# A change to a kernel

A Trainium2 kernel in raw Bass. Each change is traced through the code before it is run; then its result is given, and at the end why.

## The inputs

From the reference program:

~~~python
D_MODEL = 1024
BATCH = 1
SEQ = 256
DEPTH = 1
MLA_HEADS = 8
Q_LORA_RANK = 256
KV_LORA_RANK = 128
QK_NOPE_DIM = 64
QK_ROPE_DIM = 32
V_HEAD_DIM = 64
MLA_SCALE = (QK_NOPE_DIM + QK_ROPE_DIM) ** -0.5
Q_BLOCK = 128
RET_HEADS = 8
RET_HEAD_DIM = 64
RET_CHUNK = 128
D_MIX = MLA_HEADS * V_HEAD_DIM + RET_HEADS * RET_HEAD_DIM
D_FF = 2816
ROPE_THETA = 10000.0
EPS = 1e-6
IN_SIZES = (Q_LORA_RANK, KV_LORA_RANK, QK_ROPE_DIM,
            RET_HEADS * RET_HEAD_DIM, RET_HEADS * RET_HEAD_DIM,
            RET_HEADS * RET_HEAD_DIM, RET_HEADS * RET_HEAD_DIM)
D_IN = sum(IN_SIZES)
SPLIT_POINTS = tuple(int(s) for s in np.cumsum(IN_SIZES)[:-1])
DA_HEADS = 4
DA_HEAD_DIM = 64
DA_V_DIM = 2 * DA_HEAD_DIM
DA_QK_WIDTH = DA_HEADS * 2 * DA_HEAD_DIM
DA_WIDTH = DA_HEADS * DA_V_DIM
HB_HEADS = 4
HB_HEAD_DIM = 64
HB_WIDTH = HB_HEADS * HB_HEAD_DIM
MAX_NEG_LOGIT = 80.0
GC_HEADS = 4
GC_KEY_DIM = 32
GC_VAL_DIM = 64
GC_KEY_WIDTH = GC_HEADS * GC_KEY_DIM
GC_GATE_RANK = 16
def setup_inputs(seed=0):
    out = dict(first_inputs(seed))
    for name, value in second_inputs(seed + 1).items():
        if name != "x":
            out[name + "_2"] = value
    return out
def setup_inputs(seed=0):
    import zlib
    import numpy as np
    out = dict(_drawn_inputs(seed))
    spreads = {}
    factors = {'ffn1_norm': 5.267,
     'mix_norm': 3.255,
     'q_norm': 8.0,
     'kv_norm': 8.0,
     'ffn2_norm': 7.475,
     'final_norm': 2.731,
     'norm_mix_g_2': 3.759,
     'diff_subln_g_2': 51.918,
     'hgrn_norm_g_2': 8.0,
     'gla_gate_w2_2': 3.125,
     'gla_gate_b_2': 8.0,
     'gla_norm_g_2': 8.0,
     'norm_mlp_g_2': 8.0}
    for name, (base, spread) in spreads.items():
        noise = np.random.default_rng([zlib.crc32(name.encode()), seed]).standard_normal(out[name].shape)
        drawn = base * np.exp(spread * noise) if base else spread * noise
        out[name] = __import__('jax').numpy.asarray(drawn.astype(out[name].dtype))
    for name, factor in factors.items():
        out[name] = (out[name] * factor).astype(out[name].dtype)
    return out
~~~

## The kernel

This version passes the check below. Parts that the changes do not touch are left out, as marked.

~~~python
from contextlib import ExitStack
import numpy as np
import concourse.bass as bass
from concourse import mybir
F32 = mybir.dt.float32
F32R = mybir.dt.float32r
I32 = mybir.dt.int32
U8 = mybir.dt.uint8
ALU = mybir.AluOpType
ACT = mybir.ActivationFunctionType
AX = mybir.AxisListType
P = 128
S = 256
M = S // P
D = 1024
KD = D // P
# ... lines 17 to 25 left out
H = 8
# ... lines 27 to 30 left out
HD = 64
# ... lines 32 to 36 left out
DH = 4
NMOD = 6
LR = 16
LAM_INIT = 0.8 - 0.6 * float(np.exp(-0.3 * 0))
# ... lines 41 to 44 left out
U_UKV = U_UQ + 1
U_O = U_UKV + 1
U_F2 = U_O + 4
U_IN2 = U_F2 + U_FFN
U_LR = U_IN2 + 8
U_ATT = U_LR + 1
U_GATES = U_ATT + 6
U_UP = U_GATES + 12
U_OUT = U_UP + 4
# ... lines 54 to 65 stand in the diff
HEAD_ORDER = (0, 1, 2, 3, 4, 5, 6, 7)
def head_place(hh):
    if hh < DH:
        return (0, 2, 1, 3)[hh], 0, hh // 2, 64 * (hh % 2), 64
    return hh - DH, 1, 2, 32 * (hh - DH), 32
def build(nc, a, out):
    with ExitStack() as ctx:
# ... lines 73 to 77 left out
        def sb(name, shape, dt=F32):
            t = at(name, shape, dt, top[0])
            top[0] += (size(shape, dt) + 31) // 32 * 32
            return t
# ... lines 82 to 85 left out
        xT_hi = sb("xT_hi", [P, KD, S], F32R)
        xT_lo = sb("xT_lo", [P, KD, S], F32R)
# ... lines 88 to 99 left out
        akT = at("akT", [P, DH, S], F32, norm_row_at)
# ... lines 101 to 104 left out
        rows = sb("rows", [NROW, P])
        cols = sb("cols", [P, NROW])
# ... lines 107 to 110 left out
        lgd = sb("lgd", [P, 2, H])
        lgt = sb("lgt", [P, 2, H])
# ... lines 113 to 115 left out
        lb1 = sb("lb1", [P, 2, 2])
        lbt = sb("lbt", [P, 2, 2])
        lamp = sb("lamp", [P, 4, 64])
# ... lines 119 to 125 stand in the diff
        ss = sb("ss", [P, 2, 2, M])
        tot = sb("tot", [P, 2, M])
        rms = sb("rms", [P, M])
# ... lines 129 to 136 left out
        rowsum = sb("rowsum", [P, M, H])
        rinv = sb("rinv", [P, M, H])
        gsum = sb("gsum", [P, M, H])
        gvar = sb("gvar", [P, M, H])
        grms = sb("grms", [P, M, H])
        grstd = sb("grstd", [P, M, H])
# ... lines 143 to 157 left out
        kT = place("kT", [QK, H, S], 0)
        qf = place("qf", [P, M, H * QK], 8)
        mix_a = place("mix_a", [P, M, 512], 8)
        kf = place("kf", [P, M, H * QK], 14)
        v1 = place("v1", [P, M, H * VD], 20)
        rv = place("rv", [P, M, H * HD], 24)
        sgr = place("sgr", [P, M, H * HD], 28)
        mix_r = place("mix_r", [P, M, 512], 32)
        rqkT = place("rqkT", [P, 2, 4, S], 36)
        qT = place("qT", [QK, H, S], 36)
# ... lines 168 to 184 left out
        aqT = place("aqT", [P, DH, S], 83)
# ... lines 186 to 203 left out
        merged = place("merged", [P, M, D], 24)
# ... lines 205 to 211 left out
        def sig(name):
            if name not in named:
                named[name] = ctx.enter_context(nc.semaphore(name))
            return named[name]
# ... lines 216 to 219 left out
        def width(c):
            return {U_IN + 6: 4 * C0, U_IN + 7: 4 * C0, U_UQ: 2 * H * QK, U_UKV: D, U_LR: KD * P}.get(c, UC)
# ... lines 222 to 229 left out
        w_uq, w_ukv, w_o = blocks_of(a["w_uq"]), blocks_of(a["w_ukv"]), blocks_of(a["w_o"])
        w_ups = [blocks_of(a["w_up_a_2"]), blocks_of(a["w_up_b_2"]), blocks_of(a["w_up_c_2"])]
        w_out, w_1, w_2 = blocks_of(a["w_out_2"]), blocks_of(a["mlp_w1_2"]), blocks_of(a["mlp_w2_2"])
# ... lines 233 to 235 left out
        def _(sp):
            def load(c, pieces, i=0):
                if c >= RAW or not isinstance(i, int):
                    sp.wait_ge(lo_ready, c + 4 * i - RAW + 1)
                for dst, src in pieces:
                    sp.dma_start(dst, src).then_inc(landed[c % RAW], 16)
# ... lines 242 to 244 left out
            def kind_b(c, w, k0, n=D):
                s = slot(raw, c, 2, n)
                return [(s[:, j, :], w[:, k0 + j, 0:n]) for j in (0, 1)]
# ... lines 248 to 252 left out
            def ffn(f, u0):
                def chunk_loads(i, with_ada):
                    for w, c in ((w_gate[f], u0), (w_up[f], u0 + 2)):
                        for half in range(2):
                            k0 = 4 * half if with_ada else K_HALVES[f][half]
                            load(c + half, kind_a(c + half, w, k0, 512 * i), i)
# ... lines 259 to 265 left out
                for half in range(2):
                    c = u0 + 4 * NFULL + half
                    s = slot(raw, c, 4, 512)
                    load(c, [(s[:, :, 256 * n:256 * n + 256], w[f][:, 4 * half:4 * half + 4, 512 * NFULL:FF])
                             for n, w in enumerate((w_gate, w_up))])
                for d in range(KF // 2):
                    c = u0 + 4 * NFULL + 2 + d
                    load(c, kind_b(c, w_down[f], 2 * d))
# ... lines 274 to 280 left out
            sp.dma_start(pos_i[R_POS:R_POS + M, :], a["positions"].rearrange("b (m p) -> (b m) p", p=P))\
                .then_inc(sig("pos_in"), 16)
            sp.dma_start(x[:, :, :], a["x"].rearrange("b (m p) d -> p (b m) d", p=P)).then_inc(sig("x_in"), 16)
            def spread(dst, src, done="spread_in"):
                sp.dma_start(dst, src.partition_broadcast(P)).then_inc(sig(done), 16)
# ... lines 286 to 291 left out
            def spreads():
                spread(inv[:, :], a["inv_freq"][0, :])
                spread(lgd[:, 0, :], a["ret_decay_fwd"][0, :])
                spread(lgd[:, 1, :], a["ret_decay_bwd"][0, :])
# ... lines 296 to 302 stand in the diff
            spread(gt_row[:, 1, :], a["ada_b_2"][0, 5 * D:6 * D], "gains_in")
            for j, (n, col) in enumerate([(512, C0), (512, C0 + 512), (512, C0 + 1024), (C0, 0), (512, C0 + 1536)]):
                for half in range(2):
                    c = U_IN + 2 * j + half
                    load(c, kind_a(c, w_in, K_HALVES[1][half], col, n))
            load(U_UQ, kind_b(U_UQ, w_uq, 0, H * QK))
# ... lines 309 to 315 stand in the diff
                    c = U_IN2 + 2 * j + half if j < 4 else U_ATT + 2 * (j - 4) + half
                    load(c, kind_a(c, w_in2, 4 * half, 512 * ((j + 3) % 7)))
                if j == 3:
                    s = slot(raw, U_LR, KD, P)
                    load(U_LR, [(s[:, k:k + 4, :], w_in2[:, k:k + 4, C_LR:C_LR + P]) for k in (0, 4)])
            for j in range(6):
                for half in range(2):
                    c = U_GATES + 2 * j + half
                    load(c, kind_a(c, w_in2, 4 * half, C_LR + 2 * LR + 512 * j))
# ... lines 325 to 331 stand in the diff
                for job in range(2):
                    for half in range(2):
                        c = U_W1 + 2 * job + half
                        load(c, kind_a(c, w_1, 4 * half, 1024 * i + 512 * job), i)
            for d in range(KF2 // 2):
                load(U_W2 + d, kind_b(U_W2 + d, w_2, 2 * d))
# ... lines 338 to 341 left out
        def _(pe):
# ... lines 343 to 346 left out
            def unit_a(c, pair, k0, first, last, n=512, i=0):
                pe.wait_ge(lo_ready, c + 4 * i + 1)
                hi, lo = slot(w_hi, c, 4, n), slot(w_lo, c, 4, n)
                for m in range(M):
                    for j in range(4):
                        k = k0 + j
                        mm = three(pj[:, 2 * pair + m, 0:n], xT_hi[:, k, m * P:(m + 1) * P],
                                   xT_lo[:, k, m * P:(m + 1) * P], hi[:, j, :], lo[:, j, :],
                                   first and j == 0, last and j == 3)
                mm.then_inc(unit_done, 1)
            def job(c, pair, n=512, halves=K_HALVES[0], t=None):
                if t is not None:
                    pe.wait_ge(sig("xT_lo"), KD * t + 4)
                unit_a(c, pair, halves[0], True, False, n)
                if t is not None:
                    pe.wait_ge(sig("xT_lo"), KD * t + KD)
                unit_a(c + 1, pair, halves[1], False, True, n)
            def unit_b(c, hi_T, lo_T, k0, first, last, free=None, nk=2, n=512):
                pe.wait_ge(lo_ready, c + 1)
                hi, lo = slot(w_hi, c, nk, 2 * n), slot(w_lo, c, nk, 2 * n)
                for h in (1, 0):
                    if free:
                        free(h)
                    for m in range(M):
                        for j in range(nk):
                            k = k0 + j
                            mm = three(pj[:, 2 * h + m, 0:n], hi_T[:, k, m * P:(m + 1) * P],
                                       lo_T[:, k, m * P:(m + 1) * P], hi[:, j, h * n:(h + 1) * n],
                                       lo[:, j, h * n:(h + 1) * n], first and j == 0, last and j == nk - 1)
                    if h == 1 and last:
                        mm.then_inc(sig("half1"), 1)
                mm.then_inc(unit_done, 1)
            def turn(src, banks=range(4)):
                for b in banks:
                    for kk_ in range(2):
                        for m in range(M):
                            mm = pe.transpose(aux[:, b, kk_ * S + m * P:kk_ * S + (m + 1) * P],
                                              src(2 * b + kk_, m), ident[:, :])
                    mm.then_inc(sig("turned"), 1)
            def ffn(f, u0, t_x):
# ... lines 387 to 394 left out
                def chunk_of(i, first):
# ... lines 396 to 398 left out
                    else:
                        pe.wait_ge(sig("xT_lo"), KD * t_x + 4)
# ... lines 401 to 403 left out
                    else:
                        pe.wait_ge(sig("xT_lo"), KD * t_x + KD)
# ... lines 406 to 447 left out
            pe.transpose(pj[:, 0, 0:NROW], rows[:, :], ident[0:NROW, 0:NROW]).then_inc(sig("cols_turned"), 1)
# ... lines 449 to 475 left out
            def ret_values(h):
# ... lines 477 to 479 left out
                for m in range(M):
                    for jt in range(M):
                        mm = pe.matmul(aux[:, 2 + m, h * HD:(h + 1) * HD], rpT[:, h % 2, jt, m * P:(m + 1) * P],
                                       rv[:, jt, h * HD:(h + 1) * HD], start=(jt == 0), stop=(jt == 1))
                mm.then_inc(sig("ret_valued"), 1)
            def ret_step(s):
                if s < H:
# ... lines 487 to 514 left out
            unit_b(U_UQ, cT_hi, cT_lo, 0, True, True, r_g_read, n=384)
# ... lines 516 to 520 left out
            unit_b(U_UKV, cT_hi, cT_lo, 2, True, True, nk=1)
# ... lines 522 to 535 left out
            pe.wait_ge(sig("rpT_ready"), H)
# ... lines 537 to 564 left out
            for s in range(H + 2):
                if s < H:
                    mla_scores(s)
                if 1 <= s <= H:
# ... lines 569 to 576 stand in the diff
            pe.wait_ge(sig("x_ready"), 3)
            turn(lambda k, m: x[:, m, k * P:(k + 1) * P], (2, 3))
            pe.wait_ge(sig("x_ready"), 4)
            turn(lambda k, m: x[:, m, k * P:(k + 1) * P], (0, 1))
            ffn(1, U_F2, 3)
            pe.wait_ge(sig("xn_ready"), 1)
            turn(lambda k, m: xn[:, m, k * P:(k + 1) * P])
# ... lines 584 to 601 left out
            for k in range(KD):
                mm = three(aux[:, 0, 0:S], hi[:, k, :], lo[:, k, :], xT_hi[:, k, :], xT_lo[:, k, :],
                           k == 0, k == KD - 1)
            mm.then_inc(unit_done, 1)
            c = U_ATT
# ... lines 607 to 665 left out
            def rec_values():
                pe.wait_ge(sig("far_ready"), 1)
                for hh in HEAD_ORDER:
                    bank, kind, g, r, kd = head_place(hh)
                    for m in range(M):
                        col = kind * S + m * P
                        dst = aux[:, 2 + m, hh * HD:(hh + 1) * HD]
                        pe.matmul(dst, near[:, bank, col:col + P], v2[:, m, hh * HD:(hh + 1) * HD],
                                  start=True, stop=False)
                        mm = pe.matmul(dst, far[:, bank, col:col + P], v2[:, 1 - m, hh * HD:(hh + 1) * HD],
                                       start=False, stop=True)
                mm.then_inc(sig("rec_valued"), 1)
            def gate_unit(s):
# ... lines 679 to 685 left out
                unit_a(U_GATES + s, (j + 1) % 2, 4 * (s % 2), s % 2 == 0, s % 2 == 1)
# ... lines 687 to 700 left out
            assert 12 - LEVELS == DH - 1
            pe.wait_ge(sig("omix_ready"), 1)
            pe.wait_ge(sig("biased"), DH)
            turn(lambda k, m: omix_r[:, m, k * P:(k + 1) * P], (0, 1))
            pe.wait_ge(sig("gates_raw"), 6)
            def branch_free(n):
                def free(h):
                    if n:
                        pe.wait_ge(sig("branch_read"), 2 * n - 1 if h else 2 * n)
                return free
            pe.wait_ge(sig("xT_lo"), 5 * KD + 2)
            unit_b(U_UP, xT_hi, xT_lo, 0, True, True)
            diff_turn(DH - 1)
            diff_values(DH - 2)
            diff_values(DH - 1)
            pe.wait_ge(sig("xT_lo"), 5 * KD + 4)
            unit_b(U_UP + 1, xT_hi, xT_lo, 2, True, True, branch_free(1))
            pe.wait_ge(sig("omix_ready"), 2)
            turn(lambda k, m: omix_a[:, m, (k - 4) * P:(k - 3) * P], (2, 3))
            pe.wait_ge(sig("xT_lo"), 5 * KD + 6)
# ... lines 721 to 731 stand in the diff
                pe.wait_ge(sig("sq_ready"), n + 2 * i)
                for j in range(4):
                    for m in range(M):
# ... lines 735 to 737 left out
            def mlp_jobs(i, first):
                for par in range(2):
                    c = U_W1 + 2 * par
                    prev = not (first and par == 0)
                    if not prev:
                        pe.wait_ge(sig("xT_lo"), 7 * KD + 4)
                    unit_a(c, par, 0, True, False, i=i)
                    if not prev:
                        pe.wait_ge(sig("xT_lo"), 8 * KD)
# ... lines 747 to 752 left out
            for d in range(KF2 // 2):
# ... lines 754 to 759 left out
                unit_b(U_W2 + d, hT_hi, hT_lo, 2 * d, d == 0, d == KF2 // 2 - 1,
                       (lambda h: pe.wait_ge(sig("sq_ready"), KF2 // 4)) if d == 0 else None)
        @block.scalar
        def _(act):
            steps = [0]
            def step(ins):
                steps[0] += 1
                ins.then_inc(sig("act_step"), 1)
            def settle():
                act.wait_ge(sig("act_step"), steps[0])
            def split(c, i=0):
                act.wait_ge(landed[c % RAW], 32 * (c // RAW + 1) + 32 * i)
                if c >= SPLIT or not isinstance(i, int):
                    act.wait_ge(unit_done, c + 4 * i - SPLIT + 1)
                n = width(c)
                act.activation(w_hi[:, c % SPLIT, 0:n], raw[:, c % RAW, 0:n], ACT.Copy).then_inc(hi_ready, 1)
            def operand(t, gain=None, bias=None, order=(0, 1, 2, 3), start=0):
                for n, b in enumerate(order, start):
                    act.wait_ge(sig("turned"), 4 * t + n + 1)
                    for k in (2 * b, 2 * b + 1):
                        src, dst = aux[:, b, (k % 2) * S:(k % 2 + 1) * S], xT_hi[:, k, :]
                        if bias is not None:
                            ins = act.activation(dst, src, ACT.Identity, bias=bias[:, k:k + 1], scale=gain[:, k:k + 1])
                        elif gain is not None:
                            ins = act.activation(dst, src, ACT.Copy, scale=gain[:, k:k + 1])
                        else:
                            ins = act.activation(dst, src, ACT.Copy)
                        ins.then_inc(sig("xT_hi"), 1)
# ... lines 788 to 792 left out
            def root(n, src, dst=rms):
                act.wait_ge(sig("ss_ready"), n + 1)
                act.activation(dst[:, :], src, ACT.Sqrt, bias=eps[:, 0:1], scale=1.0 / D)\
# ... lines 796 to 802 left out
            def load_sqrt():
                act.activation(root_of_one[:, :], one[:, :], ACT.Sqrt)
# ... lines 805 to 811 left out
            def ffn(f, u0, t_stats, between=None):
                n = (NFULL + 1) * f
                def silu(i, cols=512):
                    for m in range(M):
                        ins = act.activation(chunk[:, 0, m, 0:cols], pj[:, m, 0:cols], ACT.Silu,
                                             scale=rstd[:, m:m + 1])
# ... lines 818 to 854 left out
            act.activation(cond[:, :], cols[:, R_C:R_C + KD], ACT.Silu).then_inc(sig("cond_ready"), 1)
# ... lines 856 to 862 left out
            def logs():
# ... lines 864 to 868 left out
                act.activation(lgt[:, :, :], lgt[:, :, :], ACT.Ln, bias=one[:, 0:1]).then_inc(sig("logs_out"), 1)
            ffn(0, U_F1, 0, (sines, logs))
            split(U_IN)
            operand(1, cols[:, R_MIX:R_MIX + KD], order=(2, 3, 0, 1))
# ... lines 873 to 886 left out
            for m in range(M):
                ins = act.activation(rv[:, m, :], pj[:, m, :], ACT.Copy, scale=rstd[:, m:m + 1])
# ... lines 889 to 894 left out
            for m in range(M):
                ins = act.activation(p0[:, m, :], pj[:, 2 + m, 0:C0], ACT.Copy, scale=rstd[:, m:m + 1])
# ... lines 897 to 903 left out
            step(act.activation(crms[:, :, 0], cs[:, :, 0], ACT.Sqrt, bias=eps[:, 0:1], scale=1.0 / QR))
            act.activation(crms[:, :, 1], cs[:, :, 1], ACT.Sqrt, bias=eps[:, 0:1], scale=1.0 / KVR)\
# ... lines 906 to 909 left out
            for k in range(3):
                act.activation(cT_hi[:, k, :], pj[:, 2 + k // 2, (k % 2) * S:(k % 2 + 1) * S], ACT.Copy,
                               scale=cols[:, R_Q + k:R_Q + k + 1]).then_inc(sig("cT_hi"), 1)
# ... lines 913 to 916 left out
            for m in range(M):
                ins = act.activation(sgr[:, m, :], pj[:, m, :], ACT.Silu, scale=rstd[:, m:m + 1])
# ... lines 919 to 923 left out
            for m in range(M):
                ins = act.activation(qf[:, m, :].rearrange("p (h n) -> p h n", h=2), pj[:, m:4:2, 0:384], ACT.Copy,
                                    scale=crstd[:, m, 0:1])
# ... lines 927 to 929 left out
            split(U_O)
            act.wait_ge(unit_done, U_O)
            for m in range(M):
# ... lines 933 to 935 left out
                ins = act.activation(kdst, src[:, :, :, 0:NOPE], ACT.Copy, scale=crstd[:, m, 1:2])
                ins = act.activation(vdst, src[:, :, :, NOPE:P], ACT.Copy, scale=crstd[:, m, 1:2])
            ins.then_inc(sig("kv_ready"), 1)
            split(U_O + 1)
# ... lines 940 to 944 left out
            act.activation(tmp_r[:, :, :, :].rearrange("p a m s -> p (a m s)"),
                           mix_r[:, :, :].rearrange("p m n -> p (m n)"), ACT.Square).then_inc(sig("gn_square"), 1)
            act.wait_ge(sig("gvar_ready"), 1)
            act.activation(grms[:, :, :], gvar[:, :, :], ACT.Sqrt, bias=eps[:, 0:1], scale=1.0 / HD)\
                .then_inc(sig("grms_ready"), 1)
            for h in range(H):
                act.wait_ge(sig("mla_max"), h + 1)
                if h >= 2:
                    act.wait_ge(sig("prob_turned"), h - 1)
                for m in range(M):
# ... lines 955 to 961 stand in the diff
            operand(3, cols[:, R_G2:R_G2 + KD], order=(2, 3, 0, 1))
            ffn(1, U_F2, 2)
# ... lines 964 to 980 left out
            act.activation(rms2[:, :, :], ms[:, :, :], ACT.Sqrt).then_inc(sig("rms_ready"), 1)
            operand(4, scale_m[:, :], modc[:, 0, :])
# ... lines 983 to 985 left out
            def softplus(g):
                act.wait_ge(sig("abs_z"), 1 if g.start == 0 else 2)
                step(act.activation(ee[:, :, g, :], ee[:, :, g, :], ACT.Exp, scale=-1.0))
                settle()
                act.activation(ee[:, :, g, :], ee[:, :, g, :], ACT.Ln, bias=one[:, 0:1])\
# ... lines 991 to 1011 left out
            split(U_ATT)
# ... lines 1013 to 1020 left out
            act.activation(ee[:, :, 0:2, :], ee[:, :, 0:2, :], ACT.Ln, bias=one[:, 0:1]).then_inc(sig("lb_log"), 1)
            split(U_ATT + 1)
            act.activation(lrT[:, :], aux[0:2 * LR, 0, 0:S], ACT.Copy).then_inc(sig("lrT_ready"), 1)
            split(U_ATT + 2)
            act.wait_ge(sig("gla_z"), 1)
            for d in range(2):
                ins = act.activation(zz[:, d, 2, :], aux[:, 1, d * S:(d + 1) * S], ACT.Identity,
                                    bias=cols[:, R_GB + d:R_GB + d + 1])
            ins.then_inc(sig("gla_z_read"), 1)
            def diff_exp(h):
                act.wait_ge(sig("diff_max"), h + 1)
                for j in range(2):
                    for m in range(M):
                        ins = act.activation(dmap[:, j, m, :], dmap[:, j, m, :], ACT.Exp, bias=dl[:, j, m:m + 1],
# ... lines 1035 to 1066 left out
            split(U_ATT + 3)
# ... lines 1068 to 1070 left out
            split(U_ATT + 4)
            split(U_ATT + 5)
            stage(chunk[:, 1, :, :], 1, 0, 512).then_inc(sig("staged"), 1)
            for lvl in range(1, LEVELS):
                level_exps(lvl)
                split(U_GATES + lvl - 1)
# ... lines 1077 to 1080 left out
            split(U_GATES + 8)
# ... lines 1082 to 1085 left out
            split(U_GATES + 9)
            gates_copy(3)
            split(U_GATES + 10)
            diff_exp(0)
            act.wait_ge(sig("rec_valued"), 1)
# ... lines 1091 to 1120 stand in the diff
            diff_out(3)
            act.wait_ge(sig("oa_copied"), DH)
            act.activation(sq_a[:, :, :], omix_a[:, :, :], ACT.Square).then_inc(sig("head_square"), 1)
# ... lines 1124 to 1135 stand in the diff
            split(U_W1)
            stats_by_half(4, 7)
            operand(7, scale_f[:, :], modc[:, 3, :])
# ... lines 1139 to 1171 left out
        def _(dve):
            steps = [0]
            def step(ins):
                steps[0] += 1
                ins.then_inc(sig("dve_step"), 1)
            def settle():
                dve.wait_ge(sig("dve_step"), steps[0])
            def split(c, i=0):
                dve.wait_ge(hi_ready, c + 4 * i + 1)
                n = width(c)
                dve.tensor_tensor(w_lo[:, c % SPLIT, 0:n], raw[:, c % RAW, 0:n],
                                  w_hi[:, c % SPLIT, 0:n].bitcast(F32), ALU.subtract).then_inc(lo_ready, 1)
            def operand(t, gain=None, bias=None, order=(0, 1, 2, 3), start=0):
                n = 2 * start
                for b in order:
                    for k in (2 * b, 2 * b + 1):
                        n += 1
                        src = aux[:, b, (k % 2) * S:(k % 2 + 1) * S]
                        hi, dst = xT_hi[:, k, :].bitcast(F32), xT_lo[:, k, :]
                        dve.wait_ge(sig("xT_hi"), KD * t + (n + 1) // 2 * 2)
                        if bias is not None:
                            if n > 2:
                                dve.wait_ge(sig("xT_lo"), KD * t + n - 2)
                            step(dve.tensor_scalar(biased[:, k % 2, :], src, gain[:, k:k + 1], bias[:, k:k + 1],
                                                   ALU.mult, ALU.add))
                            settle()
                            ins = dve.tensor_tensor(dst, biased[:, k % 2, :], hi, ALU.subtract)
                        else:
                            if gain is not None:
                                ins = dve.scalar_tensor_tensor(dst, src, gain[:, k:k + 1], hi, ALU.mult, ALU.subtract)
                            else:
                                ins = dve.tensor_tensor(dst, src, hi, ALU.subtract)
                        ins.then_inc(sig("xT_lo"), 1)
# ... lines 1205 to 1221 left out
            def modulation():
                dve.wait_ge(sig("mod_sum"), 1)
                for g in (0, 3):
                    ins = dve.tensor_tensor(modc[:, g:g + 2, :].rearrange("p g k -> p (g k)"),
                                            aux[:, 2, KD * g:KD * (g + 2)],
                                            cols[:, R_ADAB + KD * g:R_ADAB + KD * (g + 2)], ALU.add)
                step(ins)
                settle()
                for dst, g, r in ((scale_m, 1, R_GM2), (scale_f, 4, R_GF2)):
                    dve.scalar_tensor_tensor(dst[:, :], modc[:, g, :], 1.0, cols[:, r:r + KD], ALU.add, ALU.mult)
# ... lines 1232 to 1236 left out
            def ffn(f, u0, t_stats, between=None):
                n = (NFULL + 1) * f
                def product(i, cols=512, c0=0, pair=1):
                    dve.wait_ge(sig("silu_done"), n + i)
                    for m in range(M):
                        ins = dve.scalar_tensor_tensor(chunk[:, 1, m, 0:cols], pj[:, 2 * pair + m, c0:c0 + cols],
                                                       rstd[:, m:m + 1], chunk[:, 0, m, 0:cols], ALU.mult, ALU.mult)
# ... lines 1244 to 1294 left out
            dve.tensor_copy(rows[R_POS:R_POS + M, :], pos_i[R_POS:R_POS + M, :]).then_inc(sig("pos_row"), 1)
            dve.wait_ge(sig("cols_turned"), 1)
            dve.tensor_copy(cols[:, :], pj[:, 0, 0:NROW]).then_inc(sig("cols_ready"), 1)
# ... lines 1298 to 1304 stand in the diff
                step(ins)
                settle()
                step(dve.tensor_scalar(turns[:, 0, :, :], ang[:, 0, :, :], 1 / TURN, None, ALU.mult))
# ... lines 1308 to 1321 left out
            def logs():
                dve.scalar_tensor_tensor(lgt[:, :, :], lgd[:, :, :], -1.0, lgd[:, :, :], ALU.mult, ALU.max)
                step(dve.tensor_tensor(lamt[:, :, :], lamp[:, 0:4:2, :], lamp[:, 1:4:2, :], ALU.mult))
                lb_cols = cols[:, R_LB:R_LB + 4].rearrange("p (d g) -> p d g", d=2)
                dve.tensor_tensor(lbt[:, :, :], lb_cols, lb_cols, ALU.subtract)
                settle()
                dve.tensor_reduce(lams[:, 0:2], lamt[:, :, :], AX.X, ALU.add).then_inc(sig("logs_in"), 1)
            def masks_and_bounds():
                dve.wait_ge(sig("ramps"), 1)
# ... lines 1331 to 1337 stand in the diff
                    dve.tensor_scalar(masks[:, lvl, :], idx_x[:, :], float(2 ** lvl), None, ALU.is_ge)
                dve.wait_ge(sig("logs_out"), 1)
                step(dve.scalar_tensor_tensor(lgd[:, :, :], lgd[:, :, :], 0.0, lgt[:, :, :], ALU.min, ALU.subtract))
                dve.scalar_tensor_tensor(lams[:, 2:3], lams[:, 1:2], -LAM_INIT, lams[:, 0:1], ALU.add, ALU.subtract)
# ... lines 1342 to 1352 left out
            operand(1, cols[:, R_MIX:R_MIX + KD], order=(2, 3, 0, 1))
# ... lines 1354 to 1371 left out
            def rotate_ret(n):
                src = pj[:, 2 * n:2 * n + 2, :]
                s4 = src.rearrange("p m (h n) -> p m h n", n=HD)
                o4 = rqk[:, n, :, :].rearrange("p m (h n) -> p m h n", n=HD)
                def heads(t):
                    return t.unsqueeze(2).to_broadcast([P, M, H, 32])
# ... lines 1378 to 1386 left out
            def decayed(h):
# ... lines 1388 to 1391 left out
                for jt in range(M):
                    ins_ = dve.scalar_tensor_tensor(rpT[:, h % 2, jt, :], aux[:, h % 2, jt * S:(jt + 1) * S],
                                                    HD ** -0.5, decay[:, h % 2, P * (1 - jt):P * (1 - jt) + S],
                                                    ALU.mult, ALU.mult)
                ins_.then_inc(sig("rpT_ready"), 1)
                if h + 2 < H:
                    dve.wait_ge(sig("rpT_ready"), h + 1)
                    decay_log(h + 2)
            def heads64(t):
                return t.unsqueeze(3).to_broadcast([P, M, H, HD])
            r4 = aux[:, 2:4, :].rearrange("p m (h n) -> p m h n", n=HD)
            mr4 = mix_r[:, :, :].rearrange("p m (h n) -> p m h n", n=HD)
            def centre():
                dve.wait_ge(sig("ret_valued"), H)
                dve.wait_ge(sig("q_rot"), 1)
                step(dve.tensor_reduce(gsum[:, :, :], r4, AX.X, ALU.add))
                settle()
                step(dve.tensor_scalar(gsum[:, :, :], gsum[:, :, :], -1.0 / HD, None, ALU.mult))
                settle()
                dve.tensor_tensor(mr4, r4, heads64(gsum[:, :, :]), ALU.add).then_inc(sig("centred"), 1)
# ... lines 1412 to 1432 left out
            step(rotate(k1, k2, k1, k2, trig[:, 0, :, 32:48], trig[:, 1, :, 32:48], mix_r[:, :, 0:16],
                        mix_r[:, :, 256:272]))
# ... lines 1435 to 1439 left out
            for k in range(3):
                dve.wait_ge(sig("cT_hi"), max(k + 1, 2))
                dve.scalar_tensor_tensor(cT_lo[:, k, :], pj[:, 2 + k // 2, (k % 2) * S:(k % 2 + 1) * S],
                                         cols[:, R_Q + k:R_Q + k + 1], cT_hi[:, k, :].bitcast(F32),
# ... lines 1444 to 1454 left out
            def mla_heads(t):
                return t.unsqueeze(2).to_broadcast([P, M, H, 16])
            def mla_temp(k):
                return mix_r[:, :, 256 * k:256 * k + 128].rearrange("p m (h n) -> p m h n", n=16)
# ... lines 1459 to 1462 left out
            split(U_O)
            split(U_O + 1)
            dve.wait_ge(sig("kv_ready"), 1)
            dve.tensor_copy(kf[:, :, :].rearrange("p m (h n) -> p m h n", n=QK)[:, :, :, NOPE:QK],
                            p0[:, :, QR + KVR:C0].unsqueeze(2).to_broadcast([P, M, H, ROPE]))\
# ... lines 1468 to 1473 left out
            dve.tensor_reduce(gvar[:, :, :].rearrange("p m h -> p (m h)"),
                              tmp_r[:, :, :, :].rearrange("p a m s -> p (a m s)").rearrange("p (x n) -> p x n", n=HD),
# ... lines 1476 to 1486 left out
            for s in range(H + 1):
                if s < H:
# ... lines 1489 to 1491 left out
                if s == 1:
                    dve.wait_ge(sig("grms_ready"), 1)
                    dve.wait_ge(sig("centred"), 1)
                    step(dve.reciprocal(grstd[:, :, :], grms[:, :, :]))
                    settle()
                    step(dve.tensor_tensor(mr4, mr4, heads64(grstd[:, :, :]), ALU.mult))
# ... lines 1498 to 1510 stand in the diff
            residual(4, U_O + 3, 1.0)
            operand(3, cols[:, R_G2:R_G2 + KD], order=(2, 3, 0, 1))
# ... lines 1513 to 1515 left out
            def gained(h):
                dve.wait_ge(sig("x_ready"), 5 + (h == 0))
                cols_h = slice(512 * h, 512 * h + 512)
                dve.tensor_tensor(xn[:, :, cols_h], x[:, :, cols_h],
                                  norm_row[:, cols_h].unsqueeze(1).to_broadcast([P, M, 512]), ALU.mult)\
# ... lines 1521 to 1550 left out
            operand(4, scale_m[:, :], modc[:, 0, :])
# ... lines 1552 to 1559 left out
            dve.tensor_scalar(qt[:, 0:2, :], qt[:, 0:2, :], HD ** -0.5, None, ALU.mult).then_inc(sig("turned_read"), 1)
# ... lines 1561 to 1566 left out
            dve.scalar_tensor_tensor(ee[:, :, 0:2, :], zz[:, :, 0:2, :], -1.0, zz[:, :, 0:2, :], ALU.mult, ALU.max)\
                .then_inc(sig("abs_z"), 1)
            split(U_LR)
# ... lines 1570 to 1580 stand in the diff
                    ins = dve.tensor_tensor(dst[:, d, 0:2, :], dst[:, d, 0:2, :],
                                            by[:, d, :].unsqueeze(2).to_broadcast([P, 2, S]), ALU.mult)
                if last:
# ... lines 1584 to 1594 left out
            split(U_ATT + 1)
            dve.wait_ge(sig("lb_log"), 1)
            step(dve.tensor_tensor(ll[:, :, 0:2, :], ll[:, :, 0:2, :], ee[:, :, 0:2, :], ALU.add))
            split(U_ATT + 2)
# ... lines 1599 to 1601 left out
            split(U_ATT + 3)
# ... lines 1603 to 1607 left out
            split(U_ATT + 4)
            dve.wait_ge(sig("blocks_turned"), 4)
            dve.tensor_scalar(aqT[:, :, :].rearrange("p h s -> p (h s)"), banks(2), HD ** -0.5, None, ALU.mult)\
                .then_inc(sig("turned_read"), 1)
            split(U_ATT + 5)
# ... lines 1613 to 1619 stand in the diff
                dve.scalar_tensor_tensor(dmap[:, :, :, :].rearrange("p j m s -> p j (m s)"),
                                         dist[:, :, :].rearrange("p m s -> p (m s)").unsqueeze(1)
                                         .to_broadcast([P, 2, M * S]),
                                         -(2.0 ** (-8.0 * (h + 1) / DH)), aux[:, 0:2, :], ALU.mult, ALU.add)\
                    .then_inc(sig("biased"), 1)
# ... lines 1625 to 1630 stand in the diff
                step(dve.tensor_scalar(dr[:, 1, :], dr[:, 1, :], lams[:, 2:3], None, ALU.mult))
                for m in range(M):
                    step(dve.tensor_scalar(dmap[:, 0, m, :], dmap[:, 0, m, :], dr[:, 0, m:m + 1], None, ALU.mult))
                settle()
                for m in range(M):
                    ins_ = dve.scalar_tensor_tensor(dmap[:, 0, m, :], dmap[:, 1, m, :], dr[:, 1, m:m + 1],
                                                    dmap[:, 0, m, :], ALU.mult, ALU.add)
                ins_.then_inc(sig("diff_w"), 1)
            def read_level(n):
# ... lines 1640 to 1642 left out
                else:
                    dve.wait_ge(sig("level_read"), n)
                    ins_ = dve.copy_predicated(near[:, :, :].rearrange("p b (x t) -> p (b x) t", t=P),
                                               masks[:, n - 1, :].unsqueeze(1).to_broadcast([P, 16, P]),
# ... lines 1647 to 1651 left out
            for lvl in range(1, LEVELS):
# ... lines 1653 to 1660 left out
                split(U_GATES + lvl - 1)
                read_level(lvl - 1)
            split(U_GATES + 8)
            for n in range(2):
                v = og[:, :, n * S:(n + 1) * S].rearrange("p m (h n) -> p m h n", n=HD)
                ins = dve.tensor_tensor(v, v, headg[:, n, :].unsqueeze(1).unsqueeze(1).to_broadcast([P, M, DH, HD]),
                                        ALU.mult)
# ... lines 1668 to 1674 stand in the diff
            dve.wait_ge(sig("head_rms"), 1)
            step(dve.reciprocal(grstd[:, :, :], rinv[:, :, :]))
            settle()
            orec = omix_r[:, :, :].rearrange("p m (h n) -> p m h n", n=HD)
# ... lines 1679 to 1690 stand in the diff
                for h in (1, 0):
                    if h:
                        dve.wait_ge(sig("half1"), 6 + i)
                    else:
                        dve.wait_ge(unit_done, (U_UP + 1, U_UP + 2, U_UP + 4)[i])
                    src = pj[:, 2 * h:2 * h + 2, :]
                    g = gates[:, :, n * D + 512 * h:n * D + 512 * h + 512]
                    dst = merged[:, :, 512 * h:512 * h + 512]
                    if i == 0:
                        dve.tensor_tensor(dst, src, g, ALU.mult).then_inc(sig("branch_read"), 1)
                    else:
                        dve.tensor_tensor(g, src, g, ALU.mult).then_inc(sig("branch_read"), 1)
                        dve.wait_ge(sig("branch_read"), 2 * i + (h == 0) + 1)
                        ins_ = dve.tensor_tensor(dst, dst, g, ALU.add)
                        if i == 2:
                            ins_.then_inc(sig("merged"), 1)
# ... lines 1707 to 1712 stand in the diff
            dve.wait_ge(sig("head_rms"), 2)
# ... lines 1714 to 1731 stand in the diff
            def gated_residual(n, n_half1, last_unit, temp):
                for h in (1, 0):
                    if h:
# ... lines 1735 to 1739 left out
                    g = gt_row[:, n, 512 * h:512 * h + 512].unsqueeze(1).to_broadcast([P, M, 512])
# ... lines 1741 to 1743 left out
            gated_residual(0, 9, U_OUT + 3, part)
            normalise(4, 2)
            operand(7, scale_f[:, :], modc[:, 3, :])
# ... lines 1747 to 1783 left out
        def _(pool):
            steps = [0]
            def step(ins):
                steps[0] += 1
                ins.then_inc(sig("pool_step"), 1)
            def settle():
                pool.wait_ge(sig("pool_step"), steps[0])
# ... lines 1791 to 1796 left out
            pool.memset(eps[:, :], EPS).then_inc(sig("consts"), 1)
# ... lines 1798 to 1846 left out
~~~

## The check

Each version is built for the chip and then run in the instruction-level simulator with its race detector on. The run must end, and the outputs must be finite and agree with the reference within bounds. A version can fail by a data race, a semaphore race, a deadlock, NaN or inf, wrong values, a read of memory that it has not written, or a refusal by the build. The simulator fills memory that was never written with NaN and refuses most reads of bytes that still belong to an earlier tile.

## Change 1, to the kernel above

~~~diff
--- before.py
+++ after.py
@@ -54,12 +54,13 @@
 U_W1 = U_OUT + 4
 U_W2 = U_W1 + 16
 U_END = U_W2 + KF2 // 2
-R_G1, R_MIX, R_G2, R_GM2, R_GF2, R_ADAB, R_C, R_POS, R_Q, R_KV, R_LB, R_GB = (
-    0, 8, 16, 24, 32, 40, 88, 96, 98, 100, 101, 105)
-NROW = 107
+R_G1, R_MIX, R_G2, R_GM2, R_GF2, R_ADAB, R_C, R_POS, R_Q, R_KV, R_LB, R_GB, R_SUB = (
+    0, 8, 16, 24, 32, 40, 88, 96, 98, 100, 101, 105, 107)
+NROW = 108
 ROWS = [("ffn1_norm", R_G1, KD), ("mix_norm", R_MIX, KD), ("ffn2_norm", R_G2, KD), ("norm_mix_g_2", R_GM2, KD),
         ("norm_mlp_g_2", R_GF2, KD), ("ada_b_2", R_ADAB, 6 * KD), ("c_2", R_C, KD), ("q_norm", R_Q, 2),
-        ("kv_norm", R_KV, 1), ("hgrn_lb_logits_2", R_LB, 4), ("gla_gate_b_2", R_GB, 2)]
+        ("kv_norm", R_KV, 1), ("hgrn_lb_logits_2", R_LB, 4), ("gla_gate_b_2", R_GB, 2),
+        ("diff_subln_g_2", R_SUB, 1)]
 C_LR = 3 * 512 + 5 * 256 + 2 * 128 + 2 * 256
 K_HALVES = ((0, 4), (4, 0))
 LEVELS = 9
@@ -119,7 +120,7 @@
         lamt = sb("lamt", [P, 2, 64])
         lams = sb("lams", [P, 4])
         headg = sb("headg", [P, 2, 64])
-        subg = sb("subg", [P, P])
+        subg = sb("subg", [P, KD])
         eps = sb("eps", [P, 1])
         root_of_one = sb("root_of_one", [P, 1])
         one = sb("one", [P, 1])
@@ -296,7 +297,6 @@
                 spread(lamp[:, :, :].rearrange("p a b -> p (a b)"), a["diff_lambda_2"].rearrange("l a b -> (l a b)"))
                 spread(headg[:, 0, :], a["hgrn_norm_g_2"][0, :])
                 spread(headg[:, 1, :], a["gla_norm_g_2"][0, :])
-                spread(subg[:, :], a["diff_subln_g_2"][0, :])
             ffn(0, U_F1)
             spread(norm_row[:, :], a["final_norm"], "gains_in")
             spread(gt_row[:, 0, :], a["ada_b_2"][0, 2 * D:3 * D], "gains_in")
@@ -309,7 +309,7 @@
             s = raw[:, U_UKV % RAW, :]
             load(U_UKV, [(s[:, n:n + 512], w_ukv[:, 0, n:n + 512]) for n in (0, 512)])
             for d in range(4):
-                load(U_O + d, kind_b(U_O + d, w_o, 2 * d))
+                load(U_O + d, kind_b(U_O + d, w_o, 2 * ((d + 2) % 4)))
             ffn(1, U_F2)
             for j in range(7):
                 for half in range(2):
@@ -325,7 +325,7 @@
             for c, n, k in ((U_UP, 1, 0), (U_UP + 1, 2, 0), (U_UP + 2, 0, 0), (U_UP + 3, 0, 2)):
                 load(c, kind_b(c, w_ups[n], k))
             for d in range(4):
-                load(U_OUT + d, kind_b(U_OUT + d, w_out, 2 * d))
+                load(U_OUT + d, kind_b(U_OUT + d, w_out, 2 * ((d + 2) % 4)))
             sp.wait_ge(sig("diff_scored"), DH)
             sp.dma_start(norm_row[:, :], a["final_norm_g_2"].partition_broadcast(P)).then_inc(sig("row2_in"), 16)
             with sp.Fori(0, KF2 // 8) as i:
@@ -569,8 +569,11 @@
                     mla_prob_turn(s - 1)
                 if s >= 2:
                     mla_values(s - 2)
+                if s == H:
+                    pe.wait_ge(sig("mix_ready"), 1)
+                    turn(lambda k, m: mix_r[:, m, k * P:(k + 1) * P], (0, 1))
             pe.wait_ge(sig("mix_ready"), 2)
-            turn(lambda k, m: (mix_a if k < 4 else mix_r)[:, m, (k % 4) * P:(k % 4 + 1) * P])
+            turn(lambda k, m: mix_a[:, m, (k - 4) * P:(k - 3) * P], (2, 3))
             for d in range(4):
                 pe.wait_ge(sig("xT_lo"), 2 * KD + 2 * d + 2)
                 unit_b(U_O + d, xT_hi, xT_lo, 2 * d, d == 0, d == 3)
@@ -721,11 +724,15 @@
             unit_b(U_UP + 2, xT_hi, xT_lo, 4, True, False, branch_free(2))
             pe.wait_ge(sig("xT_lo"), 5 * KD + 8)
             unit_b(U_UP + 3, xT_hi, xT_lo, 6, False, True)
-            pe.wait_ge(sig("merged"), 2)
-            turn(lambda k, m: merged[:, m, k * P:(k + 1) * P])
+            pe.wait_ge(sig("merged"), 1)
+            turn(lambda k, m: merged[:, m, k * P:(k + 1) * P], (2, 3))
             for d in range(4):
+                if d == 1:
+                    pe.wait_ge(sig("merged"), 2)
+                    turn(lambda k, m: merged[:, m, k * P:(k + 1) * P], (0, 1))
                 pe.wait_ge(sig("xT_lo"), 6 * KD + 2 * d + 2)
-                unit_b(U_OUT + d, xT_hi, xT_lo, 2 * d, d == 0, d == 3)
+                unit_b(U_OUT + d, xT_hi, xT_lo, 2 * ((d + 2) % 4), d == 0, d == 3,
+                       (lambda h: pe.wait_ge(sig("branch_read"), 6 - h)) if d == 0 else None)
             pe.wait_ge(sig("xn_ready"), 2)
             turn(lambda k, m: xn[:, m, k * P:(k + 1) * P])
             def mlp_turn(par, i, n):
@@ -955,7 +962,8 @@
                     ins = act.activation(prob[:, h % 2, m, :], aux[:, h % 2, m * S:(m + 1) * S], ACT.Exp,
                                          bias=mx[:, h % 2, m:m + 1], accum_out=rowsum[:, m, h:h + 1])
                 ins.then_inc(sig("mla_exp"), 1)
-            operand(2)
+            operand(2, order=(0, 1))
+            operand(2, order=(2, 3), start=2)
             split(U_O + 2)
             split(U_O + 3)
             split(U_F2)
@@ -1091,30 +1099,31 @@
             act.activation(omix_r[:, :, :], aux[:, 2:4, :], ACT.Copy).then_inc(sig("rec_copied"), 1)
             act.wait_ge(sig("rec_copied"), 1)
             act.activation(sq_r[:, :, :], omix_r[:, :, :], ACT.Square).then_inc(sig("head_square"), 1)
-            act.wait_ge(sig("head_sums"), 1)
-            act.activation(rinv[:, :, :], gsum[:, :, :], ACT.Sqrt, bias=eps[:, 0:1], scale=1.0 / HD)\
-                .then_inc(sig("head_rms"), 1)
             split(U_GATES + 11)
             diff_copies(0)
             diff_exp(1)
             act.wait_ge(unit_done, U_GATES + 10)
             gates_copy(4)
-            split(U_UP)
             diff_copies(1)
             diff_out(0)
             diff_exp(2)
+            act.wait_ge(sig("head_sums"), 1)
+            act.activation(rinv[:, :, :], gsum[:, :, :], ACT.Sqrt, bias=eps[:, 0:1], scale=1.0 / HD)\
+                .then_inc(sig("head_rms"), 1)
+            split(U_UP)
             act.wait_ge(unit_done, U_UP)
             gates_copy(5)
             diff_copies(2)
+            operand(5, order=(0, 1))
             diff_exp(3)
             diff_out(1)
-            operand(5, order=(0, 1))
             act.wait_ge(sig("gates_raw"), 6)
             def sigmoid(n):
                 v = gates[:, :, n * D:(n + 1) * D]
                 act.activation(v, v, ACT.Sigmoid).then_inc(sig("gates_ready"), 1)
+            split(U_UP + 1)
             sigmoid(1)
-            split(U_UP + 1)
+            split(U_UP + 2)
             diff_copies(3)
             diff_out(2)
             sigmoid(2)
@@ -1124,12 +1133,11 @@
             act.wait_ge(sig("head_sums"), 2)
             act.activation(grms[:, :, 0:DH], gvar[:, :, 0:DH], ACT.Sqrt, bias=eps[:, 0:1], scale=1.0 / P)\
                 .then_inc(sig("head_rms"), 1)
-            split(U_UP + 2)
-            operand(5, order=(2, 3), start=2)
+            operand(5, subg, order=(2, 3), start=2)
             sigmoid(0)
             split(U_UP + 3)
             split(U_OUT)
-            operand(6)
+            operand(6, order=(2, 3, 0, 1))
             split(U_OUT + 1)
             split(U_OUT + 2)
             split(U_OUT + 3)
@@ -1298,7 +1306,7 @@
             operand(0, cols[:, R_G1:R_G1 + KD])
             split(U_F1)
             def make_angles():
-                dve.wait_ge(sig("spread_in"), 16 * 7)
+                dve.wait_ge(sig("spread_in"), 16 * 6)
                 for m in range(M):
                     for a_ in range(2):
                         ins = dve.tensor_scalar(ang[:, a_, m, :], inv[:, :], cols[:, R_POS + m:R_POS + m + 1], None, ALU.mult)
@@ -1331,7 +1339,8 @@
                 dve.scalar_tensor_tensor(dist[:, :, :], dist_r[:, :, :], -1.0, dist_r[:, :, :], ALU.mult, ALU.max)
                 dve.tensor_scalar(reach[:, 0, :], rel[:, :], 0.0, None, ALU.max)
                 dve.tensor_scalar(reach[:, 1, :], rel[:, :], -1.0, 0.0, ALU.mult, ALU.max)
-                dve.tensor_scalar(subg[:, :], subg[:, :], 1.0 - LAM_INIT, None, ALU.mult)
+                dve.tensor_scalar(subg[:, 4:KD], cols[:, R_SUB:R_SUB + 1].to_broadcast([P, 4]), 1.0 - LAM_INIT, None,
+                                  ALU.mult)
                 step(dve.tensor_tensor(idx_x[:, :], idx_i[:, 0, :], idx_i[:, 1, :], ALU.bitwise_xor))
                 settle()
                 for lvl in range(7):
@@ -1498,13 +1507,14 @@
                     settle()
                     dve.tensor_tensor(mix_r[:, :, :], mix_r[:, :, :], sgr[:, :, :], ALU.mult)\
                         .then_inc(sig("mix_ready"), 1)
+            operand(2, order=(0, 1))
             dve.wait_ge(sig("mla_valued"), H)
             step(dve.reciprocal(rinv[:, :, :], rowsum[:, :, :]))
             settle()
             dve.tensor_tensor(mix_a[:, :, :].rearrange("p m (h n) -> p m h n", n=HD),
                               pj[:, 0:2, :].rearrange("p m (h n) -> p m h n", n=HD), heads64(rinv[:, :, :]),
                               ALU.mult).then_inc(sig("mix_ready"), 1)
-            operand(2)
+            operand(2, order=(2, 3), start=2)
             split(U_O + 2)
             split(U_O + 3)
             split(U_F2)
@@ -1570,11 +1580,11 @@
             dve.wait_ge(sig("softplus"), 1)
             step(dve.scalar_tensor_tensor(ll[:, :, 0:2, :], zz[:, :, 0:2, :], 0.0, ee[:, :, 0:2, :], ALU.min,
                                           ALU.subtract))
+            split(U_ATT)
             settle()
             dve.tensor_tensor(kk[:, :, 0:2, :], ll[:, :, 0:2, :], zz[:, :, 0:2, :], ALU.subtract)
             dve.tensor_scalar(ee[:, :, 0:2, :], zz[:, :, 0:2, :], -1.0, 80.0, ALU.mult, ALU.min)\
                 .then_inc(sig("log_k"), 1)
-            split(U_ATT)
             dve.wait_ge(sig("k_exp"), 1)
             for dst, by, last in ((kk, lb1, False), (ee, lb, True)):
                 for d in range(2):
@@ -1613,7 +1623,7 @@
             dve.wait_ge(sig("normed"), 1)
             dve.wait_ge(sig("blocks_turned"), 5)
             dve.tensor_copy(akT[:, :, :].rearrange("p h s -> p (h s)"), banks(0)).then_inc(sig("turned_read"), 1)
-            def diff_softmax(h):
+            def diff_bias(h):
                 dve.wait_ge(sig("diff_scored"), h + 1)
                 if h:
                     dve.wait_ge(sig("diff_turned"), h)
@@ -1625,6 +1635,7 @@
                 dve.wait_ge(sig("biased"), h + 1)
                 dve.tensor_reduce(dl[:, :, :], dmap[:, :, :, :], AX.X, ALU.max, negate=True)\
                     .then_inc(sig("diff_max"), 1)
+            def diff_combine(h):
                 dve.wait_ge(sig("diff_exp"), h + 1)
                 step(dve.reciprocal(dr[:, :, :], dr[:, :, :]))
                 settle()
@@ -1668,7 +1679,12 @@
             step(ins)
             split(U_GATES + 9)
             split(U_GATES + 10)
-            diff_softmax(0)
+            diff_bias(0)
+            diff_combine(0)
+            diff_bias(1)
+            split(U_GATES + 11)
+            diff_combine(1)
+            diff_bias(2)
             dve.wait_ge(sig("head_square"), 1)
             dve.tensor_reduce(gsum[:, :, :], sq_r[:, :, :].rearrange("p m (h n) -> p m h n", n=HD), AX.X, ALU.add)\
                 .then_inc(sig("head_sums"), 1)
@@ -1679,12 +1695,11 @@
             step(dve.tensor_tensor(orec, orec, heads64(grstd[:, :, :]), ALU.mult))
             settle()
             dve.tensor_tensor(omix_r[:, :, :], omix_r[:, :, :], og[:, :, :], ALU.mult).then_inc(sig("omix_ready"), 1)
-            split(U_GATES + 11)
-            diff_softmax(1)
+            diff_combine(2)
+            diff_bias(3)
             split(U_UP)
-            diff_softmax(2)
-            diff_softmax(3)
             operand(5, order=(0, 1))
+            diff_combine(3)
             split(U_UP + 1)
             def branch(i, n):
                 dve.wait_ge(sig("gates_ready"), i + 1)
@@ -1707,6 +1722,7 @@
                         else:
                             step(ins_)
             branch(0, 1)
+            split(U_UP + 2)
             dve.wait_ge(sig("head_square"), 2)
             dve.tensor_reduce(gvar[:, :, 0:DH], sq_a[:, :, :].rearrange("p m (h n) -> p m h n", n=P), AX.X, ALU.add)\
                 .then_inc(sig("head_sums"), 1)
@@ -1714,18 +1730,15 @@
             step(dve.reciprocal(grstd[:, :, 0:DH], grms[:, :, 0:DH]))
             settle()
             oa = omix_a[:, :, :].rearrange("p m (h n) -> p m h n", n=P)
-            step(dve.tensor_tensor(oa, oa, grstd[:, :, 0:DH].unsqueeze(3).to_broadcast([P, M, DH, P]), ALU.mult))
-            settle()
-            dve.tensor_tensor(oa, oa, subg[:, :].unsqueeze(1).unsqueeze(1).to_broadcast([P, M, DH, P]), ALU.mult)\
+            dve.tensor_tensor(oa, oa, grstd[:, :, 0:DH].unsqueeze(3).to_broadcast([P, M, DH, P]), ALU.mult)\
                 .then_inc(sig("omix_ready"), 1)
-            split(U_UP + 2)
-            operand(5, order=(2, 3), start=2)
+            operand(5, subg, order=(2, 3), start=2)
             branch(1, 2)
             split(U_UP + 3)
             settle()
             split(U_OUT)
             branch(2, 0)
-            operand(6)
+            operand(6, order=(2, 3, 0, 1))
             for d in range(1, 4):
                 split(U_OUT + d)
             split(U_W1)
~~~

### Trace

1. Hunks in order.
- Constants: `R_SUB = 107`, `NROW = 108`, one more `ROWS` entry.
- `subg` shrinks from [P, P] to [P, KD].
- `spreads` loses the `subg` DMA (`spread_in`).
- `w_o` and `w_out` loads rotate by `2 * ((d + 2) % 4)`.
- PE: `mix_r` is turned into aux 0,1 at `s == H`, `mix_a` into aux 2,3 later.
- PE: `merged` is turned in two halves; U_OUT gets a `branch_read` wait.
- ACT: `operand(2)` is split; the `head_rms` root, `split(U_UP)`, `split(U_UP + 2)` and `operand(5, (0, 1))` move; `operand(5, ...)` gains `subg`; `operand(6)` is reordered.
- DVE: `spread_in` 7 to 6; `subg` comes from `cols`; `operand(2)` is split; `split(U_ATT)` moves up; `diff_softmax` becomes `diff_bias` and `diff_combine`; the `subg` multiply is removed; `operand(6)` is reordered.

2. Constants. Rows 105 and 106 are `R_GB`, so 107 is free. `rows[:, :]` is 108 partitions, and the transpose uses `ident[0:NROW, 0:NROW]`, giving 108 columns in `pj[:, 0, 0:NROW]`, inside one bank. `cols` grows from 428 to 432 bytes, both padded to 448. `subg` falls from 512 to 32 bytes. The loader of `ROWS` and its wait are left out; whether that wait counts `len(ROWS)` is not visible.

3. `spread_in`. The remaining spreads are `inv`, two `lgd`, `lamp` and two `headg`: six. The wait `16 * 6` is the full total, so no partial DMA can satisfy it.

4. `subg`. DVE writes columns 4..7 from `cols[:, R_SUB:R_SUB + 1].to_broadcast([P, 4])` times `1.0 - LAM_INIT`, after its own earlier copy into `cols`. Readers are `operand(5, subg, order=(2, 3), start=2)`, with k = 4..7 only, so columns 0..3 are never read. Each k is one 128-wide head of `omix_a`; after the transpose the partition is the position in the head, which is what a per-partition gain needs. ACT's read follows `head_sums` 2, posted by a far later DVE instruction on a queue the Trainium skill calls strict FIFO. A [P, 1] scale is legal on both engines. `hi` and `lo` both use the same gain.

5. `w_o` order. Does the weight match the new layout? xT k = 0..3 is now `mix_r`, k = 4..7 `mix_a`. Unit d reads xT k = 2d. Loads take rows 4, 6, 0, 2; the old layout paired rows 4..7 with `mix_r`. d = 0: `mix_r` blocks 0,1 with rows 4,5. d = 2: `mix_a` blocks 0,1 with rows 0,1. They match.

6. Early `mix_r` turn. `mix_ready` first rises in DVE's `s == 1` trip, before the `mix_a` increment on the same queue, so value 1 means `mix_r`. At `s == H` PE has just issued `mla_prob_turn(7)`, which needs `mla_exp` 8; the exps read `aux[:, h % 2]`, so scores in aux 0,1 are finished with. Could `mla_prob_turn` itself target aux 0 or 1? Its destination is left out. xT k 0..3 is overwritten only after `turned`, behind every earlier matmul on PE.

7. Counts for `operand(2)`. ACT (0,1) waits `turned` 9, 10; with `start=2` it waits 11, 12. DVE starts at n = 0 and then n = 4, waiting `xT_hi` 16+2, 16+4, then 16+6, 16+8. PE's U_O waits 18, 20, 22, 24 fit. DVE places `operand(2, order=(0, 1))` before `mla_valued`; it needs only PE's turn before `mla_values(7)` and ACT after the exp loop. No printed wait closes a cycle.

8. U_OUT. `branch(2, 0)` runs h = 1 first, so `merged` 1 covers columns 512..1023, which are k 4..7 and banks 2,3. The weights come as rows 4, 6, 0, 2, and the unit uses k = 4, 6, 0, 2: equal. `operand(6, order=(2, 3, 0, 1))` makes `xT_lo` 50, 52, 54, 56 correspond to them. Aux 2,3 were read by `operand(5)`; PE has waited `5 * KD + 8`.

9. Does U_OUT overwrite pj before branch 2 reads it? The free wait is `branch_read` 6 - h: h = 1 needs 5, h = 0 needs 6. Branch increments run 1,2 / 3,4 / 5,6 with h = 1 first. Banks 2,3 are free at 5 and banks 0,1 at 6. Units d = 1..3 follow on the same engine.

10. Does the second `merged` turn deadlock? DVE does `split(U_OUT)`, then all of `branch(2, 0)`, then `operand(6)`. PE does U_OUT with the first two tiles, waits `merged` 2, already due from the branch, and turns (0,1). DVE's `operand(6)` then finishes and splits U_OUT+1. No cycle.

11. Diff pipeline on DVE: bias0, combine0, bias1, split, combine1, bias2, head sums, omix, combine2, bias3, `split(U_UP)`, operand, combine3. ACT: exp0, exp1, exp2, root, exp3 after `operand(5)`. bias(2) posts `diff_max` 3 before `head_sums`, and ACT takes exp2 before that wait; combine(2) comes after. bias(3) posts `biased` 4, which PE's turn needs, before either `operand(5)`. Then exp3 and combine3. Each wait has its producer earlier. `dmap` is protected by `diff_turned`; `dl` and `dr` are rewritten only after the preceding combine in DVE order.

12. bias(1) now precedes `split(U_GATES + 11)`. It needs `diff_turned` 1 and `diff_scored` 2; PE's placement around gate unit 11 is left out, though `12 - LEVELS == DH - 1` ties units 9, 10, 11 to the first three heads. bias(1) before unit 11 fits that.

13. ACT now runs `diff_copies(0)`, `diff_copies(1)` and `diff_out(0)` before DVE has read `sq_r`. Does `sq_r` share bytes with their destinations? Its placement is left out, so this stays possible but unshown.

14. `split(U_UP + 2)` on both engines. ACT has it before `diff_copies(3)`, needing only older units through `unit_done`; PE's U_UP unit precedes `diff_turn(DH - 1)` and depends on `operand(5)`, already done on both. DVE has it after `branch(0, 1)`, whose `gates_ready` 1 comes from `sigmoid(1)`, earlier on ACT. It closes for any depth of two or more; `SPLIT` itself is left out.

15. `split(U_ATT)` on DVE now precedes the `log_k` increment. If ACT waited `log_k` before its own `split(U_ATT)`, the two would block. ACT's split stands just ahead of a left-out stretch that leads to the `Ln` for `lb_log`, where the `k_exp` work most naturally sits. The printed lines do not show the `log_k` wait earlier.

16. The removed `subg` multiply: `oa` is scaled once and posts `omix_ready` 2. The removed step and settle served only the second multiply.

17. Weighing: every printed count, layout and free wait agrees. The remaining risks are an unseen alias of `sq_r`, the unseen `log_k` wait, and the unseen target of `mla_prob_turn`; none is shown to fail. The riskiest new access is U_OUT writing pj before branch 2 has finished, closed by `pe.wait_ge(sig("branch_read"), 6 - h)`. The forecast is a pass.

Verdict before the run: it passes the check (chance of passing: 73 in 100).

### Result

The version passed the check.

## Why change 1 passed

A near version deadlocked:

~~~text
DeadlockException: Deadlock detected!
simulate(): machine quiescent with 65 timeline(s) still parked — deadlock:
  core 0 I-252: parked on SemWait { wait: SyncWait { sync_type: semaphore, id: 105, ant_name: Some("lo_ready"), wait_mode: sem_ge_reg, wait_value: None, wait_reg: Some("SP_tmp_249") }, receive_overhead_ns: 0 }
  core 0 I-4580: parked on SemWait { wait: SyncWait { sync_type: semaphore, id: 194, ant_name: Some("angles"), wait_mode: sem_ge_imm, wait_value: Some(1), wait_reg: None }, receive_overhead_ns: 8 }
[cut]
~~~

From that version to this one:

~~~diff
--- before.py
+++ after.py
@@ -1307,5 +1307,5 @@
             split(U_F1)
             def make_angles():
-                dve.wait_ge(sig("spread_in"), 16 * 7)
+                dve.wait_ge(sig("spread_in"), 16 * 6)
                 for m in range(M):
                     for a_ in range(2):
~~~

The rule comes from the code: a `wait_ge` passes only if the increments on its semaphore can add up to its value. `spread` adds 16 to `spread_in` per DMA unless another name is given. Change 1 removes `spread(subg[:, :], a["diff_subln_g_2"][0, :])`. Six spreads remain: `inv`, two of `lgd`, `lamp`, two of `headg`. The total is 96, and `dve.wait_ge(sig("spread_in"), 16 * 6)` asks for exactly 96, so it passes only when all six have landed.

The near version kept `16 * 7`, which is 112, and 112 never comes. In the kernel before, the seventh spread, now removed, supplied the 16 that brought the total to 112 for that same wait. VectorE then stops at the head of `make_angles`. The message shows a park on `angles` for 1, likely the engine that takes the sines, and SP parked on `lo_ready`, since VectorE's `split` no longer produces it. The cut list does not print the park on `spread_in` itself.

The gain still reaches `subg`: columns 4 to 7 are written from `cols[:, R_SUB:R_SUB + 1]`, and the only printed readers, `operand(5, subg, order=(2, 3), start=2)`, use k = 4 to 7. A hang from 112 against 96 would hold on a chip as well (not run).

The trace in hindsight. The forecast was right. Step 3 decided it: six spreads of 16 make 96, equal to `16 * 6`, and the near version shows the hang when 112 is asked for. The closing step named the `branch_read` wait as the riskiest access, and that count holds too: 5 for h = 1 and 6 for h = 0. Steps 6, 12, 13 and 15 rested on left-out lines: the target of `mla_prob_turn`, PE's placement around gate unit 11, where `sq_r` lies, and ACT's `log_k` wait. Step 2 left the count of the `ROWS` loads open. The pass settles these for the simulator with its race detector, and shows nothing about the chip.

To carry over. When a change removes one of several DMAs that count into a shared semaphore, recount the remaining increments and check that every wait on it asks for a total they can still reach.
